# A change to a kernel

A Trainium2 kernel in raw Bass. Each change is traced through the code before it is run; then its result is given, and at the end why.

## The inputs

From the reference program:

~~~python
D_MODEL = 1024
BATCH = 1
SEQ = 256
DEPTH = 1
N_BRANCH = 4
BRANCH_WIDTH = 512
RWKV_HEADS = 8
RWKV_HEAD_DIM = BRANCH_WIDTH // RWKV_HEADS
RWKV_DECAY_RANK = 64
RWKV_ICL_RANK = 64
RWKV_VALUE_RANK = 32
RWKV_GATE_RANK = 128
RWKV_LNX_EPS = 64e-5
HGRN_HEADS = 4
HGRN_HEAD_DIM = BRANCH_WIDTH // HGRN_HEADS
MLSTM_HEADS = 4
MLSTM_HEAD_DIM = BRANCH_WIDTH // MLSTM_HEADS
CHUNK = 64
LRU_BLOCKS = 8
LRU_BLOCK_DIM = BRANCH_WIDTH // LRU_BLOCKS
LRU_C = 8.0
CONV_WIDTH = 4
N_EXPERTS = 32
TOP_K = 4
D_EXPERT = 1024
SWIGLU_LIMIT = 7.0
SWIGLU_ALPHA = 1.702
EXPERT_BLOCK = 128
D_PLE = 256
LN_EPS = 1e-5
NORM_EPS = 1e-6
DEEPNORM_ALPHA = (2 * DEPTH) ** 0.25
DEEPNORM_BETA = (8 * DEPTH) ** -0.25
RWKV_SPLITS = (BRANCH_WIDTH, BRANCH_WIDTH, BRANCH_WIDTH, RWKV_DECAY_RANK, RWKV_ICL_RANK, RWKV_GATE_RANK)
RWKV_COLS = 3 * BRANCH_WIDTH + RWKV_DECAY_RANK + RWKV_ICL_RANK + RWKV_GATE_RANK
HGRN_COLS = 4 * BRANCH_WIDTH
MLSTM_COLS = 4 * BRANCH_WIDTH + 2 * MLSTM_HEADS
def setup_inputs(seed=0):
    out = dict(first_inputs(seed))
    for name, value in second_inputs(seed + 1).items():
        if name != "x":
            out[name + "_2"] = value
    return out
def setup_inputs(seed=0):
    import zlib
    import numpy as np
    out = dict(_drawn_inputs(seed))
    spreads = {}
    factors = {'rwkv_w2': 4.174,
     'rwkv_a0': 3.367,
     'rwkv_k_k': 3.4,
     'rwkv_k_a': 3.491,
     'rwkv_lnx_g': 4.004,
     'rwkv_lnx_b': 6.003,
     'hgrn_norm_w': 3.9,
     'mlstm_conv_b': 5.312,
     'mlstm_i_bias': 200.0,
     'mlstm_norm_w': 3.444,
     'lru_bx': 22.247,
     'lru_ba': 37.956,
     'router_b': 2.779,
     'expert_b_gu': 8.0,
     'expert_b_down': 6.397,
     'ln2_b': 2.947,
     'norm_g_2': 3.534,
     'b_ada_2': 8.0,
     'pool_scale_2': 2.982}
    for name, (base, spread) in spreads.items():
        noise = np.random.default_rng([zlib.crc32(name.encode()), seed]).standard_normal(out[name].shape)
        drawn = base * np.exp(spread * noise) if base else spread * noise
        out[name] = jnp.asarray(drawn.astype(out[name].dtype))
    for name, factor in factors.items():
        out[name] = (out[name] * factor).astype(out[name].dtype)
    return out
~~~

## The kernel

This version passes the check below. Parts that the changes do not touch are left out, as marked.

~~~python
import numpy as np
import concourse.bass as bass
from concourse import mybir
from contextlib import ExitStack
F32 = mybir.dt.float32
I32 = mybir.dt.int32
ALU = mybir.AluOpType
ACT = mybir.ActivationFunctionType
AX = mybir.AxisListType
P = 128
T = 256
TT = T // P
D = 1024
KD = D // P
W = 512
# ... lines 16 to 21 left out
EXPERTS = 32
CAP = 64
# ... lines 24 to 29 left out
    at = 0
# ... lines 31 to 42 left out
        at, n = CONST[name]
# ... lines 44 to 56 left out
    at = CONST["level64"][0]
# ... lines 58 to 61 left out
def by_units(w, widths):
    rows = w.reshape(KD, P, -1).transpose(1, 0, 2)
# ... lines 64 to 66 left out
    at = C_COL + 4 * W + 8
# ... lines 68 to 87 left out
    at = 0
# ... lines 89 to 159 left out
def small_no(name):
    return SMALL.index(name)
def build(nc, ins, consts, outs):
    stack = ExitStack()
    with stack:
        arena = stack.enter_context(nc.sbuf_tensor("arena", [P, ARENA], F32))
        proj_bank = [stack.enter_context(nc.psum_tensor(f"proj{i}", [P, 512], F32)) for i in range(4)]
        small_bank = [stack.enter_context(nc.psum_tensor(f"small{i}", [P, 512], F32)) for i in range(4)]
# ... lines 168 to 171 left out
        def sig(name):
            if name not in signals:
                signals[name] = stack.enter_context(nc.semaphore(name.replace(" ", "_")))
            return signals[name]
        def room(at, *shape):
            n = int(np.prod(shape))
            v = arena[:, at:at + n]
            if len(shape) == 2:
                v = v.rearrange("p (a b) -> p a b", b=shape[1])
            if len(shape) == 3:
                v = v.rearrange("p (a b c) -> p a b c", b=shape[1], c=shape[2])
            return v
# ... lines 184 to 187 left out
        at = 0
# ... lines 189 to 192 left out
        MODT = room(at, 24); at += 24
        mod_a = room(at, 8); at += 8
        XTOK = room(at, TT, D); at += TT * D
        XT = room(at, KD, T); at += KD * T
# ... lines 197 to 199 left out
        SG = room(at, KD, T)
# ... lines 201 to 214 left out
        ident = c("ident")
        zeros = YT["D"].rearrange("p a b -> p (a b)")[:, 0:T]
        at = HIGH
# ... lines 218 to 228 left out
        at = LOW
# ... lines 230 to 236 left out
        rows = room(at, 8, T); at += 2048
# ... lines 238 to 246 left out
        at = HIGH
# ... lines 248 to 263 left out
        at = LOW
# ... lines 265 to 272 left out
        at = HIGH
# ... lines 274 to 289 left out
        at = LOW
        YSB, PTT = room(at, W), room(at, TT, T); at += W
# ... lines 292 to 301 left out
        base = room(at, TT, D); at += TT * D
        ln2g, ln2b = LN2[:, 0, :], LN2[:, 1, :]
# ... lines 304 to 324 left out
        gate_bank, up_bank, y_bank, x_bank = small_bank
# ... lines 326 to 330 left out
        at = LOW - 1024
        RELB = room(at, 24)[0:32]; at += 24
        HOT = room(at, BKT)[0:32]; at += BKT
        TAB = room(at, BKT)[0:24]; at += BKT
# ... lines 335 to 341 stand in the diff
        assert at + 96 <= FREE
        gateB = room(LOW - 2 * 1024, D)
        ADAROW = room(HIGH + 8300, 2, W)
        SEL = room(HIGH + 9580, 1)
        x2 = XTOK
        HT = XT
        factors = SG[:, 0:TT, 0:P]
        at = LOW
# ... lines 350 to 355 left out
        at = HIGH
# ... lines 357 to 385 left out
        def split_tokens(name):
# ... lines 387 to 389 left out
            return HT[:, 4 * j:4 * j + 4, i * P:i * P + P]
# ... lines 391 to 451 left out
        def unit2_source(name):
            if name.startswith("Wb2"):
                src = ins["w_attn_br_2" if name[-1] == "a" else "w_pool_br_2"][0]
                return src.rearrange("(k p) n -> p k n", p=P), (KW, D)
            if name.startswith("out2"):
                half = int(name[-1])
                return ins["w_out_2"][0, :, half * W:half * W + W].rearrange("(k p) n -> p k n", p=P), (KD, W)
            return ins["w_in_2"][:, KD * COL2[name]:KD * (COL2[name] + W)].rearrange("p (k n) -> p k n", n=W), (KD, W)
        def weights2(name):
            return room(ring(unit2_no(name) + slots[1]), *unit2_source(name)[1])
# ... lines 462 to 499 left out
        def _(sp):
# ... lines 501 to 503 left out
            for n, name in enumerate(UNITS):
# ... lines 505 to 507 left out
                if n == 0:
                    for q, ks in enumerate(FIRST):
                        sp.dma_start(XT[:, ks, :], consts["x_turned"][:, ks, :]).then_inc(sig(f"first_in_{q}"), 16)
# ... lines 511 to 517 left out
                if name == "Wb A":
                    sp.wait_ge(sig("small_full"), small_no("A U0 1") + 1)
                    expert_rows(0, 0, 0)
                    sp.wait_ge(sig("small_out"), small_no("A RkT 1") + 1)
                    sp.dma_start(extra, expert_unit(1, 3)[0][:, 0:3, :]).then_inc(sig("odd_in_3"), 16)
                if name == "out 1":
                    sp.wait_ge(sig("small_full"), small_no("A Y 1") + 1)
# ... lines 525 to 540 left out
            before_two = sp.value_load(total[0:1, 0:1], min_val=EXPERTS - 3, max_val=EXPERTS * T // CAP - 3)
# ... lines 542 to 546 left out
            def expert_block(i, odd):
                e = i % EXPERTS
                for u in range(2):
                    for half in range(2):
                        sp.wait_ge(sig("gu_used"), 4 * i + (2 * u + half - 3))
# ... lines 552 to 554 left out
                sp.wait_ge(sig("y_full"), i - 1)
                down_second(e, odd, slice(0, 3))
                sp.wait_ge(sig("y_full"), i)
                down_second(e, odd, slice(3, 4))
            sp.dma_start(more[:, 0:1, :], expert_unit(1, 2)[0][:, 0:1, :]).then_inc(sig("odd_in_2"), 16)
            for u in range(2):
                for half in range(2):
                    sp.wait_ge(sig("gu_used"), 2 * u + half + 1)
# ... lines 563 to 565 left out
            sp.wait_ge(sig("y_full"), 1)
            down_second(1, True, slice(3, 4))
            down_second(2, False, slice(0, 3))
            for u in range(2):
                for half in range(2):
                    sp.wait_ge(sig("gu_used"), 4 + 2 * u + half + 1)
                    expert_rows(2, u, half)
            def next_down_ahead(i, odd):
                sp.wait_ge(sig("down_used"), i)
                down_first(i + 1, not odd)
                sp.wait_ge(sig("y_full"), i)
                down_second(i % EXPERTS, odd, slice(3, 4))
                down_second(i + 1, not odd, slice(0, 3))
            next_down_ahead(2, False)
            for u in range(2):
                for half in range(2):
                    sp.wait_ge(sig("gu_used"), 8 + 2 * u + half + 1)
                    expert_rows(3, u, half)
            sp.wait_ge(sig("y_full"), 3)
            down_second(3, True, slice(3, 4))
            with sp.Fori(4, before_two + 1, 2) as i:
                expert_block(i, False)
                expert_block(i + 1, True)
            for odd in range(2):
                for u in range(2):
                    for half in range(2):
                        sp.wait_ge(sig("gu_used"), 4 * before_two + (4 * odd + 2 * u + half + 1))
                        expert_rows(EXPERTS - 2 + odd, u, half)
            for odd in range(2):
                sp.wait_ge(sig("down_used"), before_two + odd)
                down_first(EXPERTS - 2 + odd, odd)
                sp.wait_ge(sig("y_full"), before_two + odd)
                down_second(EXPERTS - 2 + odd, odd, slice(0, 3))
                sp.wait_ge(sig("y_full"), before_two + (odd + 1))
                down_second(EXPERTS - 2 + odd, odd, slice(3, 4), last=odd == 1)
# ... lines 601 to 610 stand in the diff
                if n >= 3:
                    sp.wait_ge(*unit2_used(UNITS2[n - 3]))
                if n == 3:
                    sp.wait_ge(sig("table_stored"), 16)
                    sp.wait_ge(sig("small_full"), small_no("ada rows 5") + 1)
                    tab = bass.AP(tensor=scratch.tensor, offset=P - 1, ap=[[24 * BKT - 1, P], [BKT, 24], [1, T]])
# ... lines 617 to 623 stand in the diff
                for half in range(2):
                    cols = slice(half * W, half * W + W)
                    sp.wait_ge(sig("final_right" if half else "final"), j + 1)
                    sp.dma_start(outs[0][0, j * P:(j + 1) * P, cols], x3g[:, j, cols]).then_inc(sig("stored"), 16)
            sp.wait_ge(sig("stored"), 16 * 2 * TT)
        @block.gpsimd
        def _(pool):
# ... lines 631 to 635 left out
            pool.wait_ge(sig("proj_full"), proj_no("D xr 1") + 1)
# ... lines 637 to 640 left out
            pool.wait_ge(sig("proj_full"), proj_no("C q 1") + 1)
# ... lines 642 to 648 left out
            pool.wait_ge(sig("proj_full"), proj_no("A g 1") + 1)
            for dst, src in ((RELB, ins["rel_bias_2"]), (HOT, consts["hot"]), (TAB, consts["mask"])):
                pool.dma_start(dst, src).then_inc(sig("table_loaded"), 16)
            for l in range(2, 6):
                pool.wait_ge(sig("NTm_early"), 4)
                pool.wait_ge(sig("small_full"), small_no(f"A X{l - 1} 1") + 1)
                pool.tensor_tensor(NTm, NT, along(c("level64", l * CH, l * CH + CH), 16), ALU.mult).then_inc(sig("NTm_ready"), 1)
            pool.wait_ge(sig("small_full"), small_no("Wb C 2") + 1)
# ... lines 657 to 668 left out
            pool.wait_ge(sig("small_out"), small_no("gate8") + 1)
# ... lines 670 to 672 left out
            pool.wait_ge(sig("small_full"), small_no("O 3") + 1)
# ... lines 674 to 676 left out
        def _(pe):
# ... lines 678 to 681 left out
            def proj(name):
                n = proj_no(name)
                if n >= 4:
                    pe.wait_ge(sig("proj_out"), n - 3)
                return proj_bank[n % 4]
            def small(name):
                n = small_no(name)
# ... lines 689 to 691 left out
            def ones_channels(what, banks=(0, 1)):
                w = unit(what)
                for b in banks:
# ... lines 695 to 702 left out
                    mm.then_inc(sig("proj_full"), 1)
            def ones_tokens(what, tiles_=range(TT)):
                w = unit(what)
                for j in tiles_:
# ... lines 707 to 709 left out
                    mm.then_inc(sig("proj_full"), 1)
# ... lines 711 to 720 left out
            def ada(i):
# ... lines 722 to 731 left out
            for q, ks in enumerate(FIRST):
                pe.wait_ge(sig(f"first_in_{q}"), 32)
# ... lines 734 to 737 left out
            mm.then_inc(sig("proj_full"), 1)
# ... lines 739 to 757 left out
            mm.then_inc(sig("proj_full"), 1)
            ones_tokens("C v", (0,))
            pe.wait_ge(sig("const_loaded"), 16)
            pe.wait_ge(sig("proj_out"), proj_no("C if rows") + 1)
            pe.matmul(proj("C if")[0:8, 0:T], c("eye32", 0, 8), ifC, start=True, stop=True).then_inc(sig("proj_full"), 1)
# ... lines 763 to 785 left out
            for n in range(4):
                j = n // 2
                ps = small(f"C num {n}")
                for odd in range(2):
                    h = 2 * (n % 2) + odd
                    o, cols = ps[:, odd * (P + 1):(odd + 1) * (P + 1)], slice(h * (P + 1), (h + 1) * (P + 1))
# ... lines 792 to 853 left out
            def copied(name, i):
                pe.wait_ge(sig("small_out"), small_no(f"A {name} {i}") + 1)
            def gate_quarter(what, quarter):
# ... lines 857 to 862 left out
                if m == 1:
                    mm.then_inc(sig("proj_full"), 1)
            def to_tokens(name, src):
                for i in range(2):
# ... lines 867 to 869 left out
                    mm.then_inc(sig("proj_full"), 1)
# ... lines 871 to 873 left out
            pe.wait_ge(sig("small_out"), small_no("B cross") + 1)
# ... lines 875 to 883 left out
            for i in range(2):
                banks = [proj(f"A {nm} {i}") for nm in "wa"]
                for m in range(2):
                    for ps, lo in zip(banks, (0, 64)):
                        mm = pe.matmul(ps[:, m * T:m * T + T], WA2[lo:lo + 64, (2 * i + m) * P:(2 * i + m + 1) * P], zmix[lo:lo + 64, 12, :],
                                       start=True, stop=True)
                        if m == 1:
                            mm.then_inc(sig("proj_full"), 1)
            for i in range(2):
# ... lines 893 to 895 left out
                mm.then_inc(sig("proj_full"), 1)
# ... lines 897 to 1079 left out
            def y_of_states(j):
                pe.wait_ge(sig("A_state"), 2 * j + 1)
                banks = [small(f"A Z {j} {odd}") for odd in range(2)]
                for pair_ in range(4):
                    cols = slice(pair_ * CH, pair_ * CH + CH)
# ... lines 1085 to 1092 left out
            def rows_of_y(j):
# ... lines 1094 to 1097 left out
                for h in range(8):
                    cols = slice(h * CH, h * CH + CH)
# ... lines 1100 to 1148 left out
            def logits(j):
                pe.wait_ge(sig("router_loaded"), 96)
                pe.wait_ge(sig("small_out"), small_no(f"x1 {j} 1") + 1)
# ... lines 1152 to 1160 left out
            def embedding(i):
# ... lines 1162 to 1170 left out
                if quarter:
                    mm.then_inc(sig("proj_full"), 1)
# ... lines 1173 to 1177 left out
            mm.then_inc(sig("proj_full"), 1)
# ... lines 1179 to 1220 left out
            before_two = pe.value_load(total[0:1, 0:1], min_val=EXPERTS - 3, max_val=EXPERTS * T // CAP - 3)
            pe.wait_ge(sig("small_out"), small_no("picked") + 1)
# ... lines 1223 to 1233 left out
            pe.nop().then_inc(sig("ptw_full"), 1)
            pe.wait_ge(sig("small_out"), small_no("xg") + 1)
# ... lines 1236 to 1239 left out
            def gate_and_up(i):
                pe.wait_ge(sig("xg_ready"), i + 1)
                for k in range(KD):
# ... lines 1243 to 1249 left out
                    if k % 2:
                        mm.then_inc(sig("gu_used"), 1)
# ... lines 1252 to 1267 left out
            def down(i, odd, bank, h, last=False):
# ... lines 1269 to 1284 left out
                mm.then_inc(sig("y_full"), 1)
            def expert_step(i, tile, odd, before=None, down_now=True, embedded=False):
                gate_and_up(i)
                if before != 0:
                    if before == 1:
                        pe.wait_ge(sig("proj_out"), proj_no("pp 3") + 1)
                    pe.wait_ge(sig("y_ready"), i)
# ... lines 1292 to 1298 left out
                gather(x_bank).then_inc(sig("gathered"), 1)
# ... lines 1300 to 1325 left out
            two_steps(26, before_two + 1, None)
            a, b = before_two + 1, before_two + 2
# ... lines 1328 to 1331 left out
            down(a, False, y_bank, HM)
            h_turned(b)
            pe.wait_ge(sig("y_ready"), b)
            scatter()
            slots_turned(b, up_bank)
# ... lines 1337 to 1343 stand in the diff
                n = unit2_no(name)
                pe.wait_ge(sig(f"unit2_in_{n % 3}"), 16 * (n // 3 + (n % 3 > 0)))
                return weights2(name)
            def channels2(what, banks=(0, 1)):
                w = unit2(what)
                for b in banks:
                    name = f"{what} {b}" if what[:2] != "g2" else f"{what[:-1]}{int(what[-1]) * 2 + b}"
                    ps = proj(name)
                    for m in range(2):
                        for k in range(KD):
                            mm = pe.matmul(ps[:, m * T:m * T + T], w[:, k, (2 * b + m) * P:(2 * b + m + 1) * P], HT[:, k, :],
                                           start=k == 0, stop=k == KD - 1)
                    mm.then_inc(sig("proj_full"), 1)
            def tokens2(what, tiles_=(0, 1)):
                w = unit2(what)
                for j in tiles_:
                    ps = proj(f"{what} {j}")
                    for k in range(KD):
                        mm = pe.matmul(ps[:, :], HT[:, k, j * P:j * P + P], w[:, k, :], start=k == 0, stop=k == KD - 1)
                    mm.then_inc(sig("proj_full"), 1)
# ... lines 1364 to 1372 left out
            def ada_rows2(i):
                pe.wait_ge(sig(f"ada_in_{i}"), 16)
                ps = small(f"ada rows {4 + i}")
                for k in range(KD):
                    g = k % 4
                    mm = pe.matmul(ps[32 * g:32 * g + 32, :], CB2[:, k, :], ADAW2[i][:, k, :], start=k < 4, stop=k >= 4, skip_group_check=True)
                mm.then_inc(sig("small_full"), 1)
# ... lines 1380 to 1389 stand in the diff
                for lo, full_ in ((0, "small_full"), (4, "proj_full")):
                    if lo and j == 0:
                        pe.wait_ge(sig("seam_ready"), 2)
                    ps = proj(f"H {j}") if lo else small(f"h {j}")
# ... lines 1394 to 1409 stand in the diff
                for m in range(4):
                    mm = pe.matmul(ps[:, m:m + 1], ADAROW2[:, i, m * P:m * P + P], SEL2, start=True, stop=True)
                mm.then_inc(sig("small_full"), 1)
            def split_product(u, bank, a_name, b_name, first):
                a, b = split_tokens(a_name), split_weights(u)[b_name]
                for m in range(2):
                    for k in range(4):
                        cols = slice(m * P, m * P + P)
                        lhs, rhs = (a[:, k, :], b[:, k, cols]) if SPLIT[u][0] == "V" else (b[:, k, cols], a[:, k, :])
                        mm = pe.matmul(split_bank(u, bank)[:, cols], lhs, rhs, start=first and m == 0 and k == 0, stop=k == 3, skip_group_check=True)
# ... lines 1420 to 1429 left out
            def split_unit(u):
# ... lines 1431 to 1447 left out
                for _ in range(2):
                    pe.nop().then_inc(sig("proj_full"), 1)
            pe.wait_ge(sig("proj_out"), proj_no("V0 0") + 1)
# ... lines 1451 to 1453 left out
            pe.wait_ge(sig("proj_out"), proj_no("V0 1") + 1)
            for u in range(len(SPLIT)):
                split_unit(u)
                if u == 0:
                    pe.wait_ge(sig("small_out"), small_no("ada 5") + 1)
                    pe.transpose(small("gate8")[0:8, 0:P], MODT[:, 16:24], ident).then_inc(sig("small_full"), 1)
            def scores(p, blocks):
                for b in blocks:
                    parts = (((0, 1, 0), (1, 1, 256)), ((2, 1, 0),), ((0, 0, 0), (1, 0, 128), (2, 0, 256)))[b]
                    banks = [proj(f"L {2 * p + odd} {b}") for odd in range(2)]
                    for g, j, at_ in parts:
                        n = T if j else P
                        for odd in range(2):
# ... lines 1467 to 1469 left out
                            if (g, j, at_) == parts[-1]:
                                mm.then_inc(sig("proj_full"), 1)
# ... lines 1472 to 1478 left out
            def fill_half(n, m):
# ... lines 1480 to 1485 left out
                if m == 1:
                    mm.then_inc(sig("proj_full"), 1)
# ... lines 1488 to 1490 left out
            def weighted(p):
                ps = small(f"O {p}")
                pe.wait_ge(sig("small_out"), small_no(f"T {2 * p + 1} 2") + 1)
# ... lines 1494 to 1542 left out
        def _(act):
            count = {}
            def do(ins_, s="act_chain"):
                count[s] = count.get(s, 0) + 1
                ins_.then_inc(sig(s), 1)
                act.wait_ge(sig(s), count[s])
            def out(name, dst, func=ACT.Copy, src=None):
                n = proj_no(name)
                act.wait_ge(sig("proj_full"), n + 1)
# ... lines 1552 to 1564 left out
            for q, ks in enumerate(FIRST):
                act.dma_start(weights("D xr")[:, 0, ks, :], unit_source("D xr")[0][:, 0, ks, :]).then_inc(sig(f"first_in_{q}"), 16)
# ... lines 1567 to 1593 left out
            act.dma_start(rows[0:4, 1, :], rows[4:8, 7, :]).then_inc(sig("f_moved"), 16)
# ... lines 1595 to 1609 left out
            def rsqrt(v, wait, s, n=1):
                act.wait_ge(sig(wait), n)
                do(act.activation(v, v, ACT.Ln))
                do(act.activation(v, v, ACT.Exp, scale=-0.5), s)
# ... lines 1614 to 1648 left out
            def low_rank(nm, dst, bias, i):
                n = proj_no(f"A {nm} {i}")
                act.wait_ge(sig("proj_full"), n + 1)
# ... lines 1652 to 1686 left out
            rsqrt(stA[:, 1, 0:8], "A_var", "A_rstd", 1)
            gates("A", 3, (2,))
            log_and_exp()
            rsqrt(stA[:, 1, 8:16], "A_var", "A_rstd", 2)
            gates("A", 3, (3,))
            log_and_exp()
            rsqrt(rs1[:, 0:1], "ln1_var", "ln1_rstd", 1)
            out("pT", PTT)
            rsqrt(rs1[:, 1:2], "ln1_var", "ln1_rstd", 2)
            def embedding(i):
                half, j = divmod(i, 2)
                out(f"pp {i}", base[:, j, half * W:half * W + W])
# ... lines 1699 to 1704 left out
            act.nop().then_inc(sig("ple_sig"), 1)
            def sigmoid_of_gate(i):
                act.wait_ge(sig("g_ready"), i + 1)
                act.activation(SGH, GH, ACT.Sigmoid, scale=1.702).then_inc(sig("sig_ready"), 1)
            def h_copied(i, h):
                act.wait_ge(sig("ht_full"), i + 1)
                act.activation(h.rearrange("p m s c -> p (m s c)"), gate_bank[:, :], ACT.Copy).then_inc(sig("hm_ready"), 1)
            def y_copied(i, bank):
                act.wait_ge(sig("y_full"), i + 1)
                act.activation(YSB, bank[:, :], ACT.Copy).then_inc(sig("y_ready"), 1)
            def expert_step(i, embed, down_now=True):
                sigmoid_of_gate(i)
                act.wait_ge(sig("gathered"), i + 2)
                act.activation(XR, x_bank[:, :], ACT.Copy).then_inc(sig("rows_ready"), 1)
                h_copied(i, HM)
                act.wait_ge(sig("rows_turned"), i + 1)
                act.activation(XG.rearrange("p m s c -> p (m s c)"), up_bank[:, :], ACT.Copy).then_inc(sig("xg_ready"), 1)
                if down_now:
                    y_copied(i, y_bank)
                if embed:
                    act.wait_ge(sig("ple_full"), i - 7)
                    act.wait_ge(sig("ple_mul"), i - 7)
                    act.activation(SGP, x_bank[:, 0:P], ACT.Sigmoid).then_inc(sig("ple_sig"), 1)
# ... lines 1728 to 1732 left out
            before_two = act.value_load(total[0:1, 0:1], min_val=EXPERTS - 3, max_val=EXPERTS * T // CAP - 3)
            with act.Fori(24, before_two + 1) as i:
                expert_step(i, False)
            a, b = before_two + 1, before_two + 2
            expert_step(a, False, down_now=False)
# ... lines 1738 to 1750 stand in the diff
                for m in range(4):
                    k = 4 + m
                    do(act.activation(HT[:, k, j * P:j * P + P], proj_bank[n % 4][:, m * P:m * P + P], ACT.Identity,
                                      scale=mod_a[:, k:k + 1], bias=MODT[:, k:k + 1]), "h_high")
                act.nop().then_inc(sig("proj_out"), 1)
            def ada_rows2(i):
                n = small_no(f"ada rows {4 + i}")
                act.wait_ge(sig("small_full"), n + 1)
                act.wait_ge(sig("small_out"), n)
                act.activation(ADAROW2[:, i, :], small_bank[n % 4][:, :], ACT.Copy).then_inc(sig("small_out"), 1)
            log_and_exp()
            rsqrt(rs2[:, 0:1], "ln2_var", "ln2_rstd", 1)
# ... lines 1763 to 1772 stand in the diff
                act.wait_ge(sig("split_full"), multiplied(after, u))
                src = split_bank(u, "U")[:, 0:T].rearrange("p (m n) -> p m n", m=2)
                act.activation(split_out(u, i, j), src, ACT.Copy).then_inc(sig("split_copied"), 1)
            split_copy(0, "P1", 0, 0)
# ... lines 1777 to 1782 left out
            def exponentials(h):
                act.wait_ge(sig("max_ready"), h + 1)
                for j, (lo, n) in enumerate(((0, 768), (768, 384))):
                    v = PB[h % 4][:, lo:lo + n]
                    act.activation(v, v, ACT.Exp, scale=0.125, bias=nmax[:, h % 2, j:j + 1],
                                   accum_out=den[:, h % 2, j:j + 1]).then_inc(sig("exp_done"), 1)
# ... lines 1789 to 1807 left out
            act.wait_ge(sig("small_full"), small_no("T 5 2") + 1)
# ... lines 1809 to 1813 left out
            act.wait_ge(sig("small_out"), small_no("Wb2a 3") + 1)
            log_and_exp()
            for j, pieces in enumerate(LAST):
                for m, (n, lo, hi) in enumerate(pieces):
                    act.wait_ge(sig("x3_ready"), n + 1)
                    do(act.activation(squares[:, j, lo:hi], x3[:, j, lo:hi], ACT.Square, accum_out=ss3[:, j, m:m + 1]), "squared")
                rsqrt(rs3[:, j:j + 1], "rms_var", "rms_rstd", TT + j + 1)
                act.activation(x3g[:, j, W:D], x3g[:, j, W:D], ACT.Copy, scale=rs3[:, j:j + 1]).then_inc(sig("final_right"), 1)
        @block.vector
        def _(dve):
            count = {}
            def do(ins_, s="dve_chain"):
                count[s] = count.get(s, 0) + 1
                ins_.then_inc(sig(s), 1)
                dve.wait_ge(sig(s), count[s])
            def full(name):
                n = small_no(name)
                dve.wait_ge(sig("small_full"), n + 1)
                assert count.get("small_out", 0) == n, (name, n, count.get("small_out", 0))
                return small_bank[n % 4]
            def tiles(ps, n=T):
                return ps[:, :].rearrange("p (a b) -> p a b", b=n)
            TTn, TS, STT = dve.tensor_tensor, dve.tensor_scalar, dve.scalar_tensor_tensor
            def merge(b, first, banks=range(4)):
                for i in banks:
# ... lines 1839 to 1846 left out
                    if i == 3:
                        dve.nop().then_inc(sig("merged"), 1)
            do(dve.memset(zeros, 0.0), "zeros_set")
            do(dve.memset(SEL, 1.0))
            def ada_sum(i):
                n = unit_no(f"ada {i}")
                dve.wait_ge(sig(f"unit_in_{n % 3}"), 16 * (n // 3 + 1))
                if i > 1:
                    dve.wait_ge(sig("small_full"), small_no(f"ada {i - 2}") + 1)
# ... lines 1856 to 1859 left out
            def ada(i):
# ... lines 1861 to 1883 left out
            dve.nop().then_inc(sig("D_conv"), 1)
# ... lines 1885 to 1893 left out
            dve.nop().then_inc(sig("D_gates"), 1)
# ... lines 1895 to 1926 left out
            def conv_qk():
                conv(qk, cz, lambda tap, m: pv("mlstm_conv_w", 8 * tap + m, 8 * tap + m + 1), lambda m: pv("mlstm_conv_b", m, m + 1), 8)
                dve.nop().then_inc(sig("C_conv"), 1)
# ... lines 1930 to 1942 left out
            dve.wait_ge(sig("small_full"), small_no("C col") + 1)
# ... lines 1944 to 1951 left out
            dve.nop().then_inc(sig("C_dist"), 1)
# ... lines 1953 to 1959 left out
            dve.nop().then_inc(sig("C_weights"), 1)
# ... lines 1961 to 1969 left out
            def differences(l):
# ... lines 1971 to 1973 left out
                if l > 1:
                    dve.wait_ge(sig("small_full"), small_no(f"B level {l - 2}") + 1)
# ... lines 1976 to 2001 left out
            def level(l):
# ... lines 2003 to 2005 left out
                dve.nop().then_inc(sig("B_level"), 1)
# ... lines 2007 to 2014 left out
            dve.nop().then_inc(sig("C_done"), 1)
# ... lines 2016 to 2026 left out
            def add_level(l):
# ... lines 2028 to 2035 left out
                for ch in range(2):
                    rows_, cols = slice(CH * ch, CH * ch + CH), slice(CH * ch, CH * ch + CH)
# ... lines 2038 to 2049 left out
            dve.nop().then_inc(sig("A_mixed"), 1)
# ... lines 2051 to 2060 left out
            dve.nop().then_inc(sig("A_kksum"), 1)
# ... lines 2062 to 2103 left out
            dve.nop().then_inc(sig("B_done"), 1)
# ... lines 2105 to 2108 left out
            for l in range(1, 5):
# ... lines 2110 to 2121 left out
                if l == 1:
# ... lines 2123 to 2125 left out
                    dve.nop().then_inc(sig("table_done"), 1)
# ... lines 2127 to 2134 left out
            dve.wait_ge(sig("small_full"), small_no("A DT5 1") + 1)
# ... lines 2136 to 2150 left out
            dve.nop().then_inc(sig("A_u"), 1)
            def u_rows(ch):
# ... lines 2153 to 2157 left out
                dve.nop().then_inc(sig("A_u"), 1)
            def state(ch):
# ... lines 2160 to 2167 left out
                dve.nop().then_inc(sig("A_state"), 1)
# ... lines 2169 to 2189 left out
            def y_gated(j):
                ps = full(f"A yT {j}")
                dve.wait_ge(sig("table_stored"), 16)
                cols = slice(j * P, j * P + P)
# ... lines 2194 to 2218 left out
            def normed(dst, v, rs, b, j, rstd, done):
                dve.wait_ge(sig(rstd), j + 1)
                do(STT(dst[:, j, :], v[:, j, :], rs[:, j:j + 1], b, ALU.mult, ALU.add), done)
            dve.wait_ge(sig("ln1_loaded"), 80)
            dve.wait_ge(sig("x_loaded"), 16)
            def residual(j, half_):
                cols = slice(half_ * W, half_ * W + W)
# ... lines 2226 to 2234 left out
            dve.nop().then_inc(sig("ptw_ready"), 1)
            dve.nop().then_inc(sig("ple_mul"), 1)
# ... lines 2237 to 2268 left out
            do(STT(rank, ps[:, 0:64].rearrange("p (a b) -> p a b", b=EXPERTS), 4096.0, sel, ALU.add, ALU.mult), "small_out")
            do(TS(rank, rank, -4096.0, None, ALU.add))
            def pick(dst, e, ready, weight):
                for j in range(TT):
                    if weight:
                        op = TS(dst[:, j, :].rearrange("p (s c) -> p s c", s=2), along(c("slot"), 2), rank[:, j, bass.ds(e, 1)], gates_[:, j, bass.ds(e, 1)], ALU.is_equal, ALU.mult)
                    else:
                        op = TS(dst[:, j, :], c("slot"), rank[:, j, bass.ds(e, 1)], None, ALU.is_equal)
# ... lines 2277 to 2279 left out
            do(TS(top[:, 1:2], top[:, 0:1], float(CAP), 1.0, ALU.is_gt, ALU.add))
            for n in (2, 3):
                do(STT(top[:, 1:2], top[:, 0:1], float(n * CAP), top[:, 1:2], ALU.is_gt, ALU.add))
            do(TS(total, top[:, 1:2], float(EXPERTS), -3.0, ALU.mult, ALU.add), "total_ready")
            do(dve.tensor_copy(XR, full("picked")[:, :]), "small_out")
            dve.nop().then_inc(sig("gathered"), 1)
            do(dve.tensor_copy(XG.rearrange("p m s c -> p (m s c)"), full("xg")[:, :]), "small_out")
            dve.nop().then_inc(sig("xg_ready"), 1)
            LINKS = 3
            def expert_step(i, tile, e=None, last=False):
# ... lines 2290 to 2298 left out
                then(TS(rank[:, :, bass.ds(e, 1)], rank[:, :, bass.ds(e, 1)], -float(CAP), None, ALU.add))
# ... lines 2300 to 2303 left out
                TS(GH, gate_bank[:, :], 7.0, None, ALU.min).then_inc(sig("g_ready"), 1)
                then(TS(UH, up_bank[:, :], 7.0, -7.0, ALU.min, ALU.max))
# ... lines 2306 to 2309 left out
                STT(GH, UH, 1.0, GH, ALU.add, ALU.mult).then_inc(sig("h_ready"), 1)
# ... lines 2311 to 2313 left out
                if tile is not None:
                    dve.wait_ge(sig("ple_sig"), i - 6)
                    v = base[:, tile, bass.ds((i % 8) * P, P)]
# ... lines 2317 to 2322 left out
            dve.wait_ge(sig("ple_mul"), 17)
            do(STT(base, x1, ALPHA, base, ALU.mult, ALU.add), "ple_mul")
            before_two = dve.value_load(total[0:1, 0:1], min_val=EXPERTS - 3, max_val=EXPERTS * T // CAP - 3)
            with dve.Fori(24, before_two + 1) as i:
                expert_step(i, None)
# ... lines 2328 to 2333 stand in the diff
            def summed(j, half_):
# ... lines 2335 to 2345 stand in the diff
                    do(TS(HT[:, k, j * P:j * P + P], ps[:, k * P:k * P + P], mod_a[:, k:k + 1], MODT[:, k:k + 1], ALU.mult, ALU.add), "h_low")
                do(dve.nop(), "small_out")
            for half_ in range(2):
                dve.wait_ge(sig("experts_done"), half_ + 1)
# ... lines 2350 to 2359 stand in the diff
            x2_scaled(0)
            summed(1, 1)
            dve.nop().then_inc(sig("seam_ready"), 1)
            def rows_copied():
                count["small_out"] += 1
                dve.wait_ge(sig("small_out"), count["small_out"])
            rows_copied()
# ... lines 2367 to 2373 stand in the diff
            modulated(1)
            do(dve.memset(u0[:, :, 0:16], 0.0))
            dve.wait_ge(sig("h_high"), 4 * TT)
            for n, (a, b, op) in enumerate((("A21", "A22", ALU.add), ("S1", "A11", ALU.subtract), ("A11", "A21", ALU.subtract), ("A12", "S2", ALU.subtract))):
                do(TTn(split_tokens(f"S{n + 1}"), split_tokens(a), split_tokens(b), op), "split_sums")
# ... lines 2379 to 2392 left out
            def banks_free(u, banks):
                dve.wait_ge(sig("split_copied"), copied_out("C12", u))
                for _ in range(banks):
                    dve.nop().then_inc(sig("proj_out"), 1)
            split_weight_sums(0)
            split_add(0, "C11", "P2", "P2")
            ada(4)
            ada(5)
            for u in range(len(SPLIT)):
# ... lines 2402 to 2411 left out
                else:
                    banks_free(u, 1)
                    split_add(u, "C21", "P4", "P7")
                    dve.nop().then_inc(sig("proj_out"), 1)
            def biased(p, blocks):
                for b in blocks:
                    gs, lo, n = ((slice(0, 2), 0, T), (slice(2, 3), 2 * T, T), (slice(0, 3), 3 * T, P))[b]
                    for odd in range(2):
                        h = 2 * p + odd
                        m = proj_no(f"L {h} {b}")
                        dve.wait_ge(sig("proj_full"), m + 1)
# ... lines 2423 to 2428 left out
            def maxima(p):
                for odd in range(2):
                    for j, (lo, n) in enumerate(((0, 768), (768, 384))):
                        do(dve.tensor_reduce(nmax[:, odd, j:j + 1], PB[(2 * p + odd) % 4][:, lo:lo + n], AX.X, ALU.max))
                    do(TS(nmax[:, odd, 0:2], nmax[:, odd, 0:2], -0.125, None, ALU.mult), "max_ready")
# ... lines 2434 to 2436 left out
            def scaled(h):
# ... lines 2438 to 2440 left out
                for j, (lo, n) in enumerate(((0, 768), (768, 384))):
                    v = PB[h % 4][:, lo:lo + n]
                    do(TS(v, v, d[:, j:j + 1], None, ALU.mult), "scaled" if j else "dve_chain")
# ... lines 2444 to 2479 left out
            for i in range(2):
                ps = full(f"pool {i}")
                for m in range(2):
                    ct = 2 * i + m
                    do(STT(poolT[:, ct, :], ps[:, m * T:m * T + T], pv("pool_scale_2", ct, ct + 1), zp[:, ct, :], ALU.mult, ALU.mult),
                       "small_out" if m else "dve_chain")
            dve.nop().then_inc(sig("pool_done"), 1)
# ... lines 2487 to 2493 left out
                        do(TTn(m, m, g, ALU.add), "merged_P")
            dve.wait_ge(sig("spread_loaded"), 64)
            def last(j):
                for n, lo, hi in LAST[j]:
# ... lines 2498 to 2504 stand in the diff
                do(TS(x3g[:, j, 0:W], x3g[:, j, 0:W], rs3[:, j:j + 1], None, ALU.mult), "final")
            for j in range(TT):
                last(j)
def kernel(**inputs):
# ... lines 2509 to 2533 left out
~~~

## The check

Each version is built for the chip and then run in the instruction-level simulator with its race detector on. The run must end, and the outputs must be finite and agree with the reference within bounds. A version can fail by a data race, a semaphore race, a deadlock, NaN or inf, wrong values, a read of memory that it has not written, or a refusal by the build. The simulator fills memory that was never written with NaN and refuses most reads of bytes that still belong to an earlier tile.

## Change 1, to the kernel above

~~~diff
--- before.py
+++ after.py
@@ -335,7 +335,7 @@
         assert at <= LOW
         at = SMALLS
         G8 = room(at, P)[0:8]; at += P
-        st2 = room(at, 2, 12); mv2 = room(at + 24, 2, 2); rs2 = room(at + 28, 2); ss2 = room(at + 30, 2)
+        st2 = room(at, 2, 12); mv2 = room(at + 24, 2, 2); rs2 = room(at + 28, 2); ss2 = room(at + 34, 2, 2)
         rs3 = room(at + 32, 2); ss3 = room(at + 60, 2, 3)
         den = room(at + 44, 2, 4); nmax = room(at + 52, 2, 4)
         st1 = room(at + 66, 2, 12); mv1 = room(at + 90, 2, 2); rs1 = room(at + 94, 2)
@@ -601,10 +601,11 @@
             sp.wait_ge(sig("ple_full"), 16)
             sp.dma_start(ln2g, ins["ln2_g"][0].partition_broadcast(P)).then_inc(sig("ln2_loaded"), 16)
             sp.dma_start(ln2b, ins["ln2_b"][0].partition_broadcast(P)).then_inc(sig("ln2_loaded"), 16)
-            for i in range(2):
-                sp.wait_ge(sig("gu_used"), 4 * before_two + 12)
+            sp.wait_ge(sig("gu_used"), 4 * before_two + 12)
+            def ada_columns(i):
                 half = ins["w_ada_2"][0, :, (4 + i) * W:(5 + i) * W]
                 sp.dma_start(ADAW2[i], half.rearrange("(k p) n -> p k n", p=P)).then_inc(sig(f"ada_in_{i}"), 16)
+            ada_columns(0)
             for n, name in enumerate(UNITS2):
                 if n == 1:
                     sp.wait_ge(sig("y_full"), before_two + 3)
@@ -617,7 +618,8 @@
                     sp.dma_start(HK, tab).then_inc(sig("hankel_loaded"), 16)
                 if n == 0:
                     for m in range(4):
-                        sp.dma_start(weights2(name)[:, m::4, :], unit2_source(name)[0][:, m::4, :]).then_inc(sig(f"first_in_{m}"), 16)
+                        sp.dma_start(weights2(name)[:, 2 * m:2 * m + 2, :], unit2_source(name)[0][:, 2 * m:2 * m + 2, :]).then_inc(sig(f"first_in_{m}"), 16)
+                    ada_columns(1)
                     continue
                 sp.dma_start(weights2(name), unit2_source(name)[0]).then_inc(sig(f"unit2_in_{n % 3}"), 16)
             for j in range(TT):
@@ -1337,7 +1339,7 @@
             pe.wait_ge(sig("hm_ready"), b + 1)
             down(b, True, x_bank, HM_LAST, last=True)
             pe.wait_ge(sig("ptw_ready"), b + 2)
-            pe.wait_ge(sig("last_y_ready"), 1)
+            pe.wait_ge(sig("last_y_ready"), 2)
             for j in range(TT):
                 scatter((j,), counted=True)
             def unit2(name):
@@ -1380,10 +1382,10 @@
             def busy(bank, n, cols=W):
                 for _ in range(n):
                     pe.matmul(bank[:, 0:cols], ident, CO[:, 0:cols], start=True, stop=True)
-            busy(gate_bank, 2)
+            busy(gate_bank, 3)
             pe.wait_ge(sig("seam_ready"), 1)
             ada_rows2(0)
-            busy(small_bank[small_no("ada rows 5") % 4], 3)
+            busy(small_bank[small_no("ada rows 5") % 4], 1)
             w = weights2("V0")
             for j in range(TT):
                 pe.wait_ge(sig("x2n_done"), j + 1)
@@ -1394,16 +1396,15 @@
                     for m in range(4):
                         mm = pe.matmul(ps[:, m * P:m * P + P], x2[:, j, (lo + m) * P:(lo + m + 1) * P], factors[:, j, :], start=True, stop=True)
                     mm.then_inc(sig(full_), 1)
+                ps = proj(f"V0 {j}")
+                for k in range(KD):
+                    if j == 0 and k % 2 == 0:
+                        pe.wait_ge(sig(f"first_in_{k // 2}"), 48)
+                    pe.wait_ge(sig("h_high" if k > 3 else "h_low"), 4 * j + k % 4 + 1)
+                    mm = pe.matmul(ps[:, :], HT[:, k, j * P:j * P + P], w[:, k, :], start=k == 0, stop=k == KD - 1)
+                mm.then_inc(sig("proj_full"), 1)
                 if j == 0:
                     ada_rows2(1)
-                ps = proj(f"V0 {j}")
-                for m in range(4):
-                    if j == 0:
-                        pe.wait_ge(sig(f"first_in_{m}"), 48)
-                    for k, piece in ((m, "h_low"), (4 + m, "h_high")):
-                        pe.wait_ge(sig(piece), 4 * j + m + 1)
-                        mm = pe.matmul(ps[:, :], HT[:, k, j * P:j * P + P], w[:, k, :], start=m == 0 and k == 0, stop=m == 3 and k > 3)
-                mm.then_inc(sig("proj_full"), 1)
             pe.wait_ge(sig("small_out"), small_no("ada rows 5") + 1)
             for i in range(2):
                 ps = small(f"ada {4 + i}")
@@ -1738,13 +1739,14 @@
             sigmoid_of_gate(b)
             y_copied(a, y_bank)
             h_copied(b, HM_LAST)
-            y_copied(b, x_bank)
-            act.wait_ge(sig("y_ready"), before_two + 3)
-            act.nop().then_inc(sig("last_y_ready"), 1)
+            act.wait_ge(sig("y_full"), b + 1)
+            act.activation(YSB[:, 0:T], x_bank[:, 0:T], ACT.Copy).then_inc(sig("last_y_ready"), 1)
             def squares_of_x2(j):
-                act.wait_ge(sig("x2_done"), j + 1)
-                do(act.activation(base[:, j, :], x2[:, j, :], ACT.Square, accum_out=ss2[:, j:j + 1]), "squared")
-                rsqrt(ss2[:, j:j + 1], "rms_var", "rms_rstd", j + 1)
+                for half_ in range(2):
+                    cols = slice(half_ * W, half_ * W + W)
+                    act.wait_ge(sig("x2_done"), 2 * j + half_ + 1)
+                    do(act.activation(base[:, j, cols], x2[:, j, cols], ACT.Square, scale=1.0 / 32.0, accum_out=ss2[:, j, half_:half_ + 1]), "squared")
+                rsqrt(ss2[:, j, 0:1], "rms_var", "rms_rstd", j + 1)
             def modulated(j):
                 n = proj_no(f"H {j}")
                 act.wait_ge(sig("proj_full"), n + 1)
@@ -1763,10 +1765,10 @@
             squares_of_x2(0)
             ada_rows2(0)
             modulated(0)
-            ada_rows2(1)
             rsqrt(rs2[:, 1:2], "ln2_var", "ln2_rstd", 2)
             squares_of_x2(1)
             out("V0 0", vK[0][:, 0, :])
+            ada_rows2(1)
             modulated(1)
             out("V0 1", vK[0][:, 1, :])
             def split_copy(u, after, i, j):
@@ -2328,6 +2330,7 @@
             expert_step(before_two + 1, None, EXPERTS - 2)
             expert_step(before_two + 2, None, EXPERTS - 1, last=True)
             dve.wait_ge(sig("y_full"), before_two + 3)
+            dve.tensor_copy(YSB[:, T:W], x_bank[:, T:W]).then_inc(sig("last_y_ready"), 1)
             do(dve.tensor_copy(CB2, over(PV2[:, 0:8], 32)))
             do(dve.tensor_reduce(SEL2, ident.rearrange("p (a b) -> p a b", b=32)[:, :, 0], AX.X, ALU.add), "seam_ready")
             dve.wait_ge(sig("ln2_loaded"), 32)
@@ -2335,11 +2338,11 @@
                 dve.wait_ge(sig("experts_done"), 2 * j + half_ + 1)
                 do(dve.tensor_copy(base[:, j, half_ * W:half_ * W + W], acc_bank[2 * j + half_][:, :]))
             def rms(j):
-                dve.wait_ge(sig("squared"), j + 1)
-                do(TS(ss2[:, j:j + 1], ss2[:, j:j + 1], 1.0 / D, 1e-6, ALU.mult, ALU.add), "rms_var")
+                dve.wait_ge(sig("squared"), 2 * j + 2)
+                do(TS(ss2[:, j, 0:1], ss2[:, j, 0:1], ss2[:, j, 1:2], 1e-6, ALU.add, ALU.add), "rms_var")
             def x2_scaled(j):
                 dve.wait_ge(sig("rms_rstd"), j + 1)
-                do(TS(factors[:, j, :], ident, ss2[:, j:j + 1], None, ALU.mult), "x2n_done")
+                do(TS(factors[:, j, :], ident, ss2[:, j, 0:1], None, ALU.mult), "x2n_done")
             def modulated(j):
                 ps = full(f"h {j}")
                 for k in range(4):
@@ -2350,10 +2353,14 @@
                 do(dve.bn_stats(st2[:, 0, 6 * half_:6 * half_ + 6], acc_bank[half_][:, :]))
             do(dve.bn_aggr(mv2[:, 0, :], st2[:, 0, :]))
             do(TS(rs2[:, 0:1], mv2[:, 0, 1:2], 1e-5, None, ALU.add), "ln2_var")
+            def normed_half(j, half_):
+                cols = slice(half_ * W, half_ * W + W)
+                dve.wait_ge(sig("ln2_rstd"), j + 1)
+                do(STT(x2[:, j, cols], base[:, j, cols], rs2[:, j:j + 1], ln2b[:, cols], ALU.mult, ALU.add), "x2_done")
             for half_ in range(2):
                 cols = slice(half_ * W, half_ * W + W)
                 do(STT(base[:, 0, cols], acc_bank[half_][:, :], mv2[:, 0, 0:1], ln2g[:, cols], ALU.subtract, ALU.mult))
-            normed(x2, base, rs2, ln2b, 0, "ln2_rstd", "x2_done")
+                normed_half(0, half_)
             summed(1, 0)
             rms(0)
             half_stats(base, st2, 1, 0)
@@ -2367,7 +2374,8 @@
             modulated(0)
             half_stats(base, st2, 1, 1)
             centred(base, st2, mv2, rs2, ln2g, 1, "ln2_var")
-            normed(x2, base, rs2, ln2b, 1, "ln2_rstd", "x2_done")
+            normed_half(1, 0)
+            normed_half(1, 1)
             rms(1)
             x2_scaled(1)
             rows_copied()
@@ -2498,7 +2506,7 @@
                     do(TTn(x3[:, j, lo:hi], full(f"mix2 {n}")[:, 0:hi - lo], gateB[:, lo:hi], ALU.mult), "small_out")
                     do(TTn(x3[:, j, lo:hi], x3[:, j, lo:hi], x2[:, j, lo:hi], ALU.add), "x3_ready")
                     do(TTn(x3g[:, j, lo:hi], x3[:, j, lo:hi], fing[:, lo:hi], ALU.mult))
-                dve.wait_ge(sig("squared"), TT + n + 1)
+                dve.wait_ge(sig("squared"), 2 * TT + n + 1)
                 do(dve.tensor_reduce(rs3[:, j:j + 1], ss3[:, j, 0:len(LAST[j])], AX.X, ALU.add))
                 do(TS(rs3[:, j:j + 1], rs3[:, j:j + 1], 1.0 / D, 1e-6, ALU.mult, ALU.add), "rms_var")
                 dve.wait_ge(sig("rms_rstd"), TT + j + 1)
~~~

### Trace

1. The hunks in order:
   - `ss2` moves from `at + 30` (two words) to `at + 34` (2x2 words).
   - SP waits once on `gu_used`. `ada_columns(1)` now follows the V0 weight DMAs, whose chunks become `2*m:2*m+2`.
   - PE waits for `last_y_ready` 2 instead of 1.
   - The `busy` counts change from 2 and 3 to 3 and 1.
   - PE issues V0 in k order, and `ada_rows2(1)` moves behind `V0 0`.
   - ACT copies only `x_bank[:, 0:T]`. Its squares run per half with scale 1/32, and its `ada_rows2(1)` follows `out("V0 0")`.
   - DVE copies `x_bank[:, T:W]`, `rms` adds two halves, `normed_half` replaces `normed` for x2, and the last `squared` wait starts from `2 * TT`.

2. Does the new `ss2` overlap a neighbour? It takes words 34 to 37 of SMALLS after G8. `rs3` is 32-33, `den` 44-51, `nmax` 52-59, `ss3` 60-65, `st1` 66-89, `mv2` 24-27 and `rs2` 28-29. The interval is free among the printed views and lies below the 96 words of the assert.

3. Are the weights complete before V0 reads them? For m = 0, 1, 2, 3 the DMAs fill k = 0-1, 2-3, 4-5 and 6-7. Each adds 16 to `first_in_m`, which stood at 32. PE waits for 48 on `first_in_{k // 2}` at k = 0, 2, 4, 6. Each odd k is covered by the wait just before it.

4. HT reads: at j = 0, k = 0 the wait is `h_low` 1. At k = 3 it is `h_low` 4, at k = 4 `h_high` 1 and at k = 7 `h_high` 4. At j = 1 the last one is `h_high` 8. DVE and ACT each increment once per k, in this order. `start` falls at k = 0 and `stop` at k = 7, one group per bank.

5. Does moving `ada_rows2(1)` make a cycle? PE runs ada rows 4, h 0 and H 0, V0 0, ada rows 5, h 1. The `small_full` order is unchanged, because V0 counts on `proj_full`. DVE runs `modulated(0)`, tile 1's normed halves, `rms(1)`, `x2_scaled(1)`, then the second `rows_copied()`. ACT runs `squares_of_x2(1)`, `out("V0 0")`, `ada_rows2(1)`, `modulated(1)`. `out("V0 0")` needs the h_low and h_high of tile 0, not those of tile 1. ACT `ada_rows2(1)` needs `small_out` through h 0, which DVE gave earlier. PE waits for `x2n_done` 2 after ada rows 5, and DVE gives it before its second wait. No cycle forms. Whether `vK[0]` overlays `ADAW2[1]`, which PE may still be reading during `out("V0 0")`, lies in lines left out.

6. ADAW2 loads: `ada_columns(1)` remains behind `gu_used` at `4 * before_two + 12` and ahead of the n = 1 wait. `ada_in_0` and `ada_in_1` are separate signals, so PE's wait of 16 on each names one DMA.

7. The square counts: for j = 0, ACT waits for `x2_done` 1 and 2. For j = 1 it waits for 3 and 4. DVE increments once in each `normed_half`. `squared` reaches 2 then 4, and `rms(j)` waits for `2*j+2`. The final pieces begin at 5, matching `2 * TT + n + 1` at n = 0. `rms_var` still rises once per tile, so its `TT + j + 1` wait holds.

8. Could ACT overwrite `base` while DVE uses it? ACT writes `base[:, 0, 0:512]` after `normed_half(0, 0)` has completed and signalled. DVE then works on columns 512-1023. For tile 1, centring is complete before either half signal, and the remaining read is of the other half.

9. Values: (x/32) squared is x squared over 1024, so the two accumulators add to the mean. `TS(..., ss2[:, j, 1:2], 1e-6, ALU.add, ALU.add)` then adds epsilon. A per-partition fp32 scalar in SBUF and an fp32 immediate are operands the Trainium skill, VectorE: DVE Perf Modes, allows. Both halves are written before they are read, by `squared` 2 or 4.

10. YSB: can either new write meet an old read or write? PE waits for `y_ready` b, scatters a, and issues `down(b)` later. PE finishes matmuls in order, so `y_full` b+1 also follows that scatter. ACT's earlier whole-YSB write precedes the same scatter. The new halves are 0-255 and 256-511. Each writer increments `last_y_ready`, and PE's value 2 requires both. The bytes and the count are ordered.

11. `x_bank`: are the two copies ordered with each other? ACT has
    `act.wait_ge(sig("y_full"), b + 1)`
    `act.activation(YSB[:, 0:T], x_bank[:, 0:T], ACT.Copy)`.
    DVE has
    `dve.wait_ge(sig("y_full"), before_two + 3)`
    `dve.tensor_copy(YSB[:, T:W], x_bank[:, T:W])`.
    As b = before_two + 2, both waits are for exactly before_two + 3. Neither engine waits for the other before its copy.

12. Do disjoint columns separate those reads? `x_bank` is `small_bank[3]`, declared [P, 512] F32: 2048 bytes per partition, one bank. ACT reads bytes 0-1023 and DVE bytes 1024-2047, in all four quadrants. The Trainium skill, PSUM — Partial Sum Buffer, counts ScalarE reading beside VectorE reading as a collision, disjoint columns included, unless quadrants or banks differ. It names the result as an error and wrong read data. Here the quadrants and the bank are the same.

13. Does earlier work stagger the engines enough to order them? ACT has finished `h_copied(b, HM_LAST)`, since PE's `down(b)` waits for `hm_ready` b+1. DVE's next act is its `y_full` wait. One increment normally releases both copies, of 256 columns each. The joint `last_y_ready` wait comes after them and gives no order between the reads. Before the change ACT alone read this bank.

14. PE's later use of the bank is guarded: the `h 1` products follow `last_y_ready` 2. `busy(gate_bank, 3)` repeats a write to a bank whose `h_copied` read ended before `down(b)`.

15. Weighing: layout, counts, RMS arithmetic and hand-offs close on printed lines. The remaining fault is two engines reading one PSUM bank, released by the same semaphore value with no edge between them. It arises before the seam's other changes on PE, ACT and DVE. The forecast is a PSUM bank conflict. What stays uncertain is whether the detector counts two reads as one, since byte-wise they are disjoint and harmless.

Verdict before the run: it fails with a data race (chance of passing: 46 in 100).

### Result

The version failed with a data race.

~~~text
PsumBankConflict: PSUM bank conflict (core 0): Activation READ(small3) and the earlier DVE READ(small3) both use PSUM bank 7, partitions 0-31, and nothing orders them: the earlier instruction is DVE instruction #823 and engine Activation is only synchronized with DVE instructions through #821.
Prior Instruction I-8179 : DVE TensorCopy wait:S[y_full]>=R[DVE_tmp_8148] out=[dt.float32@arena_set+16424:[[56272, 128], [1, 256]]] in=[dt.float32@small3_set+256:[[512, 128], [1, 256]]]  update:S[last_y_ready]++1
Current Instruction I-6353 : ACT Activation wait:S[y_full]>=R[Activation_tmp_6338] out=[dt.float32@arena_set+16168:[[56272, 128], [1, 256]]] in=[dt.float32@small3_set:[[512, 128], [1, 256]], 0, 1, 0] func=ActivationFunctionType.Copy  update:S[last_y_ready]++1
~~~

## Trying a fix

Steps 11 to 13 found this: the Activation READ is ACT's `x_bank[:, 0:T]` copy, and DVE instruction #823 copies `x_bank[:, T:W]`; ACT is synchronized only through #821, on bank 7. The repair must order the copies; a DVE wait on ACT's increment does so.

~~~diff
--- before.py
+++ after.py
@@ -2331,4 +2331,5 @@
             expert_step(before_two + 2, None, EXPERTS - 1, last=True)
             dve.wait_ge(sig("y_full"), before_two + 3)
+            dve.wait_ge(sig("last_y_ready"), 1)
             dve.tensor_copy(YSB[:, T:W], x_bank[:, T:W]).then_inc(sig("last_y_ready"), 1)
             do(dve.tensor_copy(CB2, over(PV2[:, 0:8], 32)))
~~~

ACT raises `last_y_ready` to 1 when its read completes, and only then can DVE read the bank and raise it to 2, which PE still awaits. DVE's increment is ordered after its own wait, so the count stays sound. ACT's copy awaits only `y_full`, so no cycle forms. The main risk is a second fault hidden so far, most likely `out("V0 0")` writing `vK[0]` over `ADAW2[1]`, whose placement is left out. Chance of passing: 77 in 100.

The patched version passed the check.

The run confirms that the added wait orders the two reads and that no further fault shows, `vK[0]` over `ADAW2[1]` included, where the forecast guessed at left-out lines; the patched version was not run on a chip. The patch cures the fault and gives up the overlap of the half copies. "The repair must order the copies" is too strong: one engine copying the whole bank would do too.

## Why change 1 failed

The deciding rule comes from the Trainium skill, PSUM — Partial Sum Buffer: ScalarE and VectorE may not access one bank and quadrant at the same time, even for two reads of disjoint columns. Before the change `y_copied(b, x_bank)` made ACT the only reader there.

A chip would be exposed too: the page reports `PSUM_COLLISION` and mostly wrong data for reads that overlap in time. This kernel on a chip was not run.

The trace in hindsight. The forecast of the failure was right, and steps 11 to 13 decided it. Step 15 is false where it says "byte-wise they are disjoint and harmless": the bytes are disjoint, but the reads are not harmless, as step 12 had stated. The result settles step 15's doubt whether the detector counts two reads: it does. Step 5 leaves the overlay of `vK[0]` and `ADAW2[1]` to left-out lines. The patched version keeps that order and raised no fault.

To carry over. When a copy out of one PSUM bank is split between ScalarE and VectorE, check for an edge between the two reads or for different banks or quadrants; disjoint columns and a joint wait afterwards do not separate them.
